# A change to a kernel

A Trainium2 kernel in raw Bass. Each change is traced through the code before it is run; then its result is given, and at the end why.

## The inputs

From the reference program:

~~~python
D_MODEL = 1024
BATCH = 1
SEQ = 256
DEPTH = 1
MEM_LEN = 256
EPS = 1e-6
D_FF = 2816
FFN_RES_WEIGHT = 0.5
CONV_A_WIDTH = D_MODEL
CONV_A_K = 3
SSM_D_INNER = 2 * D_MODEL
SSM_HEAD_DIM = 64
SSM_HEADS = SSM_D_INNER // SSM_HEAD_DIM
SSM_GROUPS = 4
SSM_STATE = 128
SSM_CONV_K = 4
SSM_CHUNK = 128
SSM_CONV_CH = SSM_D_INNER + 2 * SSM_GROUPS * SSM_STATE
XATTN_HEADS = 4
XATTN_HEAD_DIM = D_MODEL // XATTN_HEADS
XATTN_SCALE = 1.0 / math.sqrt(XATTN_HEAD_DIM)
IN_SIZES = (CONV_A_WIDTH, CONV_A_WIDTH, CONV_A_WIDTH,
            SSM_D_INNER, SSM_CONV_CH, SSM_HEADS,
            D_MODEL, D_MODEL)
D_IN_PROJ = sum(IN_SIZES)
IN_SPLITS = tuple(int(v) for v in np.cumsum(IN_SIZES)[:-1])
DEPTH_2 = 2
N_A_LAYERS = DEPTH_2 // 2
N_B_LAYERS = DEPTH_2 - N_A_LAYERS
GDN_HEADS = 6
GDN_DK = 128
GDN_DV = 128
GDN_QK_W = GDN_HEADS * GDN_DK
GDN_V_W = GDN_HEADS * GDN_DV
CONV_K = 4
CHUNK = 64
SWA_HEADS = 12
SWA_KV_HEADS = 2
SWA_DH = 64
SWA_GROUP = SWA_HEADS // SWA_KV_HEADS
def setup_inputs(seed=0):
    out = dict(first_inputs(seed))
    for name, value in second_inputs(seed + 1).items():
        if name != "x":
            out[name + "_2"] = value
    return out
def setup_inputs(seed=0):
    import zlib
    import numpy as np
    out = dict(_drawn_inputs(seed))
    spreads = {}
    factors = {'ffn1_norm': 3.738,
     'ssm_conv_b': 3.065,
     'ssm_d': 6.445,
     'ssm_norm': 4.315,
     'xattn_norm': 8.0,
     'mem_norm': 8.0,
     'ffn2_norm': 6.115,
     'ln_mix_2': 3.074,
     'ln_ffn_2': 2.882,
     'ln_mem_2': 8.0,
     'gdn_norm_2': 5.333,
     'swa_sinks_2': 43.401,
     'ln_kv_2': 8.0}
    for name, (base, spread) in spreads.items():
        noise = np.random.default_rng([zlib.crc32(name.encode()), seed]).standard_normal(out[name].shape)
        drawn = base * np.exp(spread * noise) if base else spread * noise
        out[name] = jnp.asarray(drawn.astype(out[name].dtype))
    for name, factor in factors.items():
        out[name] = (out[name] * factor).astype(out[name].dtype)
    return out
~~~

## The kernel

This version passes the check below. Parts that the changes do not touch are left out, as marked.

~~~python
from contextlib import ExitStack
import numpy as np
import concourse.bass as bass
from concourse import mybir
F32 = mybir.dt.float32
F32R = mybir.dt.float32r
I32 = mybir.dt.int32
ALU = mybir.AluOpType
ACT = mybir.ActivationFunctionType
AX = mybir.AxisListType
P = 128
S = 256
D = 1024
KT = D // P
# ... lines 15 to 93 left out
GAINS = ["ffn1_norm", "mix_norm", "mem_norm", "xattn_norm", "ffn2_norm", "ln_mem_2", "final_norm",
         "ln_mix_a", "ln_ffn_a", "ln_kv_2", "ln_mix_b", "ln_ffn_b", "ln_final_2"]
# ... lines 96 to 105 left out
NORM = {
    "mix": ("ffn0_down", "mix_norm"), "xattn": ("mix", "xattn_norm"), "ffn1": ("xo", "ffn2_norm"),
    "final": ("ffn1_down", "final_norm"), "mix_a": ("final", "ln_mix_a"), "ffn2": ("wo0", "ln_ffn_a"),
    "kv": ("ffn2_down", "ln_kv_2"), "ffn3": ("wo1", "ln_ffn_b"), "out": ("ffn3_down", "ln_final_2"),
# ... lines 110 to 113 left out
TURN = {n: i for i, n in enumerate([n for n in NORM if n != "final"])}
# ... lines 115 to 121 left out
def build(nc, x_in, mem_in, mem2_in, pos_in, w_in, par_in, ident_in, ones_in, tri_in, lvl_in, rope_in,
          band_in, out):
    ctx = ExitStack()
    with ctx:
# ... lines 126 to 134 left out
        u_hi = place("u_hi", [P, KT, S], F32R, 72)
        u_lo = place("u_lo", [P, KT, S], F32R, 80)
# ... lines 137 to 139 left out
        WB = HB + 44
# ... lines 141 to 152 left out
        xf = place("xf", [P, KT, S], F32, WB + 24)
        xn = place("xn", [P, 2, D], F32, WB + 8)
        turn_diag = place("turn_diag", [P, P], F32, WB + 8)
        junk = {n: place("junk", [P, D], F32, WB + {"xattn": 40, "ffn1": 32}.get(n, 16)) for n in STAT}
        gfin = place("gfin", [P, D], F32, WB + 20)
        gdiag = place("gdiag", [P, KT, P], F32, WB + 24)
        um_hi = place("um_hi", [P, KT, S], F32R, WB + 40)
        um_lo = place("um_lo", [P, KT, S], F32R, WB + 48)
        out_t = place("out_t", [P, KT, S], F32, WB + 24)
        sq_main = place("sq_main", [P, KT, S], F32, WB + 8)
        sq_mem = place("sq_mem", [P, KT, S], F32, WB + 16)
        mem_t = place("mem_t", [P, KT, S], F32, WB + 56)
        act_g = [place("act_g", [P, 2, S], F32, WB + 2 * i) for i in range(2)]
        hid = [place("hid", [P, 2, S], F32, WB + 4 + 2 * i) for i in range(2)]
        cv = place("cv", [P, KT, S], F32, WB)
        cc = place("cc", [P, KT, S], F32, WB + 8)
# ... lines 169 to 178 left out
        mm_hi = place("mm_hi", [P, KT, S], F32R, WB + 24)
        mm_lo = place("mm_lo", [P, KT, S], F32R, WB + 32)
        k_t = place("k_t", [P, KT, S], F32, WB + 16)
        v_n = place("v_n", [P, 2, D], F32, WB + 56)
        q_t = place("q_t", [P, KT, S], F32, WB)
# ... lines 184 to 234 left out
        bank = [ctx.enter_context(nc.psum_tensor(f"bank{i}", [P, 2, S], F32)) for i in range(8)]
        NB = 4
        FB = [2, 1, 0]
        TB = 3
        acs_dram = nc.dram_tensor("acs_scratch", [32, S], F32).ap()
        sems = {}
        def sem(name):
            if name not in sems:
                sems[name] = ctx.enter_context(nc.semaphore(name))
            return sems[name]
        raw_landed = [sem(f"raw_landed{i}") for i in range(RAW)]
        hi_made, split_done, piece_done, row_free = sem("hi_made"), sem("split_done"), sem("piece_done"), sem("row_free")
        unit_done, unit_free = sem("unit_done"), sem("unit_free")
        s0_done, acc_part, x_up, x_turned, x_in_done = sem("s0_done"), sem("acc_part"), sem("x_up"), sem("x_turned"), sem("x_in_done")
        n_sq, n_sd, n_rs, n_xn, n_t, n_hi, n_lo = [sem(f"norm_{s}") for s in ("sq", "sd", "rs", "xn", "t", "hi", "lo")]
        m_sq, m_sum, m_sd, m_rs, m_t, mem_hi, mem_lo = [sem(f"mem_{s}") for s in ("sq", "sum", "sd", "rs", "t", "hi", "lo")]
        for s in ("loaded_x0", "loaded_x1", "loaded_par", "loaded_const", "loaded_mem", "loaded_mem2", "loaded_lvl", "loaded_pos", "loaded_band",
                  "still_set", "first_low", "ffn_act", "ffn_t", "ffn_hi", "ffn_lo", "short_act", "short_cv", "conv_tap", "conv_first", "conv_act", "short_hi",
                  "short_lo", "row_step", "scratch", "bc_landed0", "bc_landed1", "seg", "seg_exp", "decay", "skip_x", "y_mm", "y_gated",
                  "g_sq", "g_ms", "g_rs", "z_tanh", "half_set", "g_n", "y_t", "y_hi", "y_lo", "mg_part", "merged", "mg_t", "m_hi", "m_lo", "at_score",
                  "at_max", "at_row", "at_exp", "at_den", "at_p", "at_hi", "sink_up", "band_up", "at_rec", "rope_cs", "zeroed", "mem_heads", "s_step", "gl_sq", "gl_sum",
                  "gl_root", "gl_rs", "picks", "pick_zero", "g_step", "gseg", "ex_done", "ex_free", "gexp", "gdecay", "lev_q", "full_zero", "full_diag", "vb_made", "eye_set", "o_eps", "go_ms", "mem_tree", "o_made", "o_used", "go_sq",
                  "go_sum", "go_root", "go_rs", "go_hi", "rope_tab", "rope_sin", "rope_t", "gain_diag", "out_made", "out_rest", "part_sq", "part_ms", "turn_diag",
                  "out_done"):
            sem(s)
        W = sems
        def bank_of(u):
            return bank[5 + u % 3]
        def done(stage, n=None):
            return P0[stage] + 2 * (NUM[stage] if n is None else n)
        def x_at(name, s):
            change = NORM[name][0]
            k = UPDATES.index(change)
            return 4 * k + (4 if s else 3 if KIND.get(change) == "proj" else 2)
        def stat_of(name, what):
            o = 6 * (STAT[name] % 2) + 2 * ("sum", "root", "rstd").index(what)
            return stats[:, o:o + 2]
        def turn_banks(name):
            if name in ("xattn", "ffn1", "ffn2", "ffn3", "mix_a", "out"):
                return [4, 5, 6, 7]
            g = G0[{"mix": "gate_a", "kv": "kv_v"}[name]]
            return [(g + 2) % 4, (g + 3) % 4, 4, 5]
        def proj_bank(name, s, p):
            if name == "wo1":
                return bank[(G0["mq1"] + s + p * (3 - 2 * s)) % 4]
            return bank[4 + 2 * s + p] if name == "mix" else bank[[FB[0], FB[2], FB[1], TB][2 * s + p]]
        def row_bank(r):
            if r >= G0["mq1"]:
                return bank[(G0["mq1"] + (r - G0["mq1"]) % 2) % 4] if r < G0["q1"] + 3 else bank[r % 4]
            return bank[r % 4]
        score_banks = [bank[G0["kv_v"] % 4], bank[G0["kv_k"] % 4], bank[4]]
        def y_bank(g, c):
# ... lines 287 to 292 stand in the diff
        ROW_STEPS = ["alog", "abs", "exp", "one", "ln", "den", "rec", "ratio", "log1p", "tiny", "sum", "dt", "la", "ones", "scan"]
        GDN_STEPS = ["zero", "bias"] + ROW_STEPS + ["bexp", "bone", "brec"]
        def chain(eng, s, steps, name, make):
            i = steps.index(name)
            if i:
                eng.wait_ge(s, i)
            make().then_inc(s, 1)
        def unit_of(stage, what, i):
            return U0[stage] + att_seq(len(HEADS[stage]), PER[stage]).index((what, i))
        def tail_unit(name):
            return U0["tail"] + TAIL.index(name)
        def memory_bank(i):
            return bank[(3, 4, 3, 0)[i]]
        def o_bank(n):
            return bank[(2, 3, 1, 0)[n]]
        def out_unit(stage, o):
            return unit_of(stage, "O", o)
        def run(steps):
            for _ in steps:
                pass
        def out_tile(stage, o):
            return o + 6 if stage == "matt0" or o < 2 else o - 2
        def stat(q, i):
            return small[:, 8 * q + 2 * (i % 4):8 * q + 2 * (i % 4) + 2]
        def flat(b):
            return b[:].rearrange("p a c -> p (a c)")
        def quads(b, n=4):
            return b[:].rearrange("p a (k c) -> p (a k) c", k=2)[:, 0:n, :]
        def four(t, k4, s):
            return t[:, 4 * k4:4 * k4 + 4, s * P:s * P + P]
        block = ctx.enter_context(nc.Block())
        @block.sync
        def _(sp):
            for q, (c, h) in enumerate(PIECES):
                if q in (1, 2):
                    a = slice(4 * q - 4, 4 * q)
                    sp.dma_start(xf[:, a, :], x_in[:, a, :]).then_inc(W[f"loaded_x{q - 1}"], 16)
                if q == 4:
                    sp.dma_start(ident[:], ident_in).then_inc(W["loaded_const"], 16)
                    sp.dma_start(ones[:], ones_in).then_inc(W["loaded_const"], 16)
                    sp.dma_start(tri[:], tri_in).then_inc(W["loaded_const"], 16)
                if q >= RAW:
# ... lines 335 to 343 stand in the diff
        def _(pool):
            def lows(a, n):
                for q in range(a, n):
                    pool.wait_ge(hi_made, q + 1)
                    nc.gpsimd.tensor_tensor(w_lo[:, q % RAW, :], raw[:, q % RAW, :],
                                            w_hi[:, q % HI, :].bitcast(F32), ALU.subtract).then_inc(split_done, 1)
            def group_rstd(g):
                a = slice(2 * g, 2 * g + 2)
                pool.wait_ge(W["g_sq"], 2 * g + 2)
                nc.gpsimd.tensor_scalar(ostat[:, 1, a], ostat[:, 0, a], 1.0 / 512, EPS, ALU.mult, ALU.add).then_inc(W["g_ms"], 1)
                pool.wait_ge(W["g_ms"], g + 1)
                nc.gpsimd.tensor_tensor(ostat[:, 2, a], ostat[:, 1, a], minus_half[:], ALU.pow).then_inc(W["g_rs"], 1)
            def first_low(q):
                pool.wait_ge(hi_made, q + 1)
                for k in range(4):
                    a = slice(k * S, k * S + S)
                    m = nc.gpsimd.tensor_tensor(w_lo[:, q, a], raw[:, q, a], w_hi[:, q, a].bitcast(F32), ALU.subtract)
                    m.then_inc(W["first_low"] if k < 3 else split_done, 1)
            def half_low(q):
                pool.wait_ge(hi_made, q + 1)
                for k in range(2):
                    a = slice(512 * k, 512 * k + 512)
                    m = nc.gpsimd.tensor_tensor(w_lo[:, q, a], raw[:, q, a], w_hi[:, q, a].bitcast(F32), ALU.subtract)
                m.then_inc(split_done, 1)
            first_low(0)
            first_low(1)
            half_low(2)
            pool.wait_ge(split_done, 4)
            half_low(4)
            half_low(5)
            lows(6, P0["z"] + 12)
            pool.wait_ge(W["half_set"], 1)
            for g in range(4):
                group_rstd(g)
            pool.wait_ge(split_done, P0["z"] + 28)
            lows(P0["z"] + 28, P0["wo0"] - 1)
            for n in range(3):
                pool.wait_ge(W["gexp"], n + 1)
                nc.gpsimd.tensor_tensor(gdec[:, 2 * n:2 * n + 2, :], gdec[:, 2 * n:2 * n + 2, :],
                                        tri[:].unsqueeze(1).to_broadcast([P, 2, 384]), ALU.mult).then_inc(W["gdecay"], 1)
            lows(P0["wo0"] - 1, P0["wo0"] + 4)
            lows(P0["wo0"] + 4, NPIECE)
        @block.tensor
        def _(pe):
            mm = nc.tensor.matmul
            def row_stage(name, hi, lo, ready=None, tiles=2, sub=None, halves=(0, 1)):
                j0, n = sub or (0, NUM[name])
                for j in range(j0, j0 + n):
                    b = row_bank(G0[name] + j)
                    if name == "q1" and j:
                        pe.wait_ge(row_free, G0[name] + j - 1)
# ... lines 395 to 410 left out
            def nat_piece(name, j, h, b, hi, lo, between=None, ready=None):
                q = P0[name] + 2 * j + h
                pe.wait_ge(split_done, q + 1)
                for s in range(2):
# ... lines 415 to 418 left out
                    for k in range(4):
# ... lines 420 to 422 left out
                        m = mm(b[:, s, :], lo[:, kt, a], w_hi[:, q % HI, c], start=False, stop=kt == KT - 1 and s == 1, skip_group_check=True)
                m.then_inc(piece_done, 1)
            def half_pair(b, hi, lo, s, q, ready=None):
                h = PIECES[q][1]
                for k in range(4):
# ... lines 428 to 434 left out
                    m = mm(b[:], lo[:, kt, a], w_hi[:, q % HI:q % HI + 2, c], start=False, stop=kt == KT - 1, skip_group_check=True)
# ... lines 436 to 483 left out
                        if d == 0:
                            pe.wait_ge(split_done, P0[name] + q + 1)
                        m = part(q, 0, d)
                    m.then_inc(acc_part, 1)
                for q in range(n - tail, n - 2):
                    part(q, 1, 0)
                    part(q, 1, 1).then_inc(piece_done, 1)
                if halfway and tail > 2:
                    halfway()
                part(n - 2, 1, 0)
                part(n - 1, 1, 0).then_inc(acc_part, 1)
                if halfway and tail == 2:
                    halfway()
                part(n - 2, 1, 1).then_inc(piece_done, 1)
                part(n - 1, 1, 1).then_inc(piece_done, 1)
            def proj_stage(name, hi, lo, ready, halfway=None, pairs=(0, 1)):
                for p in pairs:
                    for h, s in ((0, 0), (0, 1), (1, 0), (1, 1)) if p == 0 else ((0, 0), (1, 0), (0, 1), (1, 1)):
                        q = P0[name] + 4 * p + 2 * h
                        if s == 0:
                            pe.wait_ge(split_done, q + 2)
                        m = half_pair(proj_bank(name, s, p), hi, lo, s, q, ready if p == 0 else None)
                        if s:
                            m.then_inc(piece_done, 2)
                        elif h:
                            m.then_inc(acc_part, 1)
                        if halfway and (p, h, s) == (1, 0, 1):
                            halfway()
            def first_pair(name, hi, lo, kts, ready):
                for kt in kts:
                    q = P0[name] + 2 * (kt // 4)
                    if kt in (6, 0):
                        pe.wait_ge(split_done, q + 2)
                    c = slice(kt % 4 * S, kt % 4 * S + S)
                    for s in range(2):
                        ready(s, kt)
                        b, a = proj_bank(name, s, 0)[:], slice(s * P, s * P + P)
                        mm(b, hi[:, kt, a], w_hi[:, q % HI:q % HI + 2, c], start=kt == 6, stop=False)
                        mm(b, hi[:, kt, a], w_lo[:, q % RAW:q % RAW + 2, c], start=False, stop=False)
                        m = mm(b, lo[:, kt, a], w_hi[:, q % HI:q % HI + 2, c], start=False, stop=kt == 5)
                        if kt == 5 and s == 0:
                            m.then_inc(acc_part, 1)
                    if kt in (3, 5):
                        m.then_inc(piece_done, 2)
            def turn(name, s, src=x):
                i = TURN[name]
                if src is x:
                    pe.wait_ge(x_up, x_at(name, s))
                for k4 in range(2):
                    if src is not x:
                        pe.wait_ge(n_xn, XN0[name] + 2 * s + k4 + 1)
                    for kt in range(4 * k4, 4 * k4 + 4):
# ... lines 536 to 548 stand in the diff
                return lambda kt: pe.wait_ge(n_lo, 16 * SPL[name] + 8 + kt + 1)
            def mem_sum(k, sq, b):
                if k:
                    pe.wait_ge(m_sd, k)
                pe.wait_ge(W["mem_tree"], 3 * k + 3)
                mm(b[:, 0, :], ones[:], sq[:, 0, :], start=True, stop=True).then_inc(m_sum, 1)
            def start_unit(u):
                if u >= 3:
                    pe.wait_ge(unit_free, u - 2)
                return bank_of(u)
            def hid_turn(f, j):
                pe.wait_ge(row_free, G0[f"ffn{f}_up"] + 2 * j + 2)
                if 11 * f + j:
                    pe.wait_ge(W["ffn_lo"], 11 * f + j)
                for t in range(2):
                    for s in range(2):
                        m = nc.tensor.transpose(bank[TB][:, t, s * P:s * P + P], hid[j % 2][:, s, t * P:t * P + P], ident[:])
                m.then_inc(W["ffn_t"], 1)
            def ffn(f, between, ready, before_down=None, halfway=None, late=None):
                name = f"ffn{f}_up"
                if G0[name]:
                    pe.wait_ge(row_free, G0[name])
                for j in range(11):
                    by_halves = f and j == 0
                    if (f, j) == (0, 0):
                        for c in range(2):
                            first_piece(c, ready)
                        between(0)
                        between(1)
                    parts = ((0, 0), (1, 0), (0, 1), (1, 1)) if by_halves else ((0, 0), (0, 1), (1, 0), (1, 1))
                    for h, s in parts if f or j else parts[2:]:
                        q, r = P0[name] + 4 * j + 2 * h, 2 * j + s
                        if q and (by_halves or s == 0):
                            pe.wait_ge(split_done, q + 2)
                        if h == 0 and r >= 3:
                            pe.wait_ge(row_free, G0[name] + r - 2)
                        m = half_pair(bank[FB[r % 3]], u_hi, u_lo, s, q, ready if j == 0 else None)
                        if s:
                            m.then_inc(piece_done, 2)
                        elif h:
                            m.then_inc(s0_done, 1)
                        if f and j == 0 and h == 0:
                            between(s)
                        elif h == 0 and s:
                            hid_turn(f, j - 1)
                            if late and j == 9:
                                late()
                if before_down:
                    before_down()
                acc_stage(f"ffn{f}_down", lambda q: pe.wait_ge(W["ffn_lo"], 11 * f + q // 2 + 1),
                          lambda: hid_turn(f, 10), halfway, tail=2 if f == 1 else 5)
# ... lines 600 to 979 left out
            def half_tiles(s, kts):
                for kt in kts:
# ... lines 982 to 1025 left out
            for s in range(2):
                if s:
                    scaled_turn("kv", 0)
                for kt in range(KT):
# ... lines 1030 to 1033 left out
                    m = mm(b[:, s, :], h_lo[:, kt, a], w_hi[:, q % HI, c], start=False, stop=kt == KT - 1 and s == 1, skip_group_check=True)
# ... lines 1035 to 1085 left out
            def wo1_tiles(*kts):
                first_pair("wo1", h_hi, h_lo, kts, lambda s, kt: pe.wait_ge(unit_free, att2_unit("O", kt - 6 if kt >= 6 else kt + 2) + 1))
# ... lines 1088 to 1140 left out
        def _(act):
            fn = nc.scalar.activation
            def col(name, i=0, p0=0, p1=P):
                return par[p0:p1, PC[name] + i:PC[name] + i + 1]
# ... lines 1145 to 1165 left out
            def root(name, s=None):
                a = slice(0, 2) if s is None else slice(s, s + 1)
                act.wait_ge(n_sq, 2 * STAT[name] + (2 if s is None else s + 1))
                fn(stat_of(name, "root")[:, a], stat_of(name, "sum")[:, a], ACT.Sqrt, bias=col("eps"), scale=1.0 / D).then_inc(n_sd, 2 if s is None else 1)
            def last_square(name, k):
# ... lines 1171 to 1176 left out
                fn(mean, half, ACT.Identity, bias=col("eps"), scale=1.0 / D).then_inc(W["part_ms"], 1)
# ... lines 1178 to 1181 left out
                fn(stat_of(name, "root")[:, 1:2], stat_of(name, "sum")[:, 1:2], ACT.Sqrt, bias=mean, scale=1.0 / D).then_inc(n_sd, 1)
            def normalised(name, s):
                act.wait_ge(n_rs, 2 * STAT[name] + s + 1)
                for k4 in range(2):
                    a = slice(512 * k4, 512 * k4 + 512)
                    fn(xn[:, s, a], x[:, s, a], ACT.Identity, scale=stat_of(name, "rstd")[:, s:s + 1]).then_inc(n_xn, 1)
            def hi_part(name, s, gain, dst=u_hi, turn=None, fed_to=None):
                for kt in range(KT):
# ... lines 1190 to 1193 left out
                    elif kt % 4 == 0:
                        act.wait_ge(n_t, 4 * TURN[name] + 2 * s + kt // 4 + 1)
                    fn(dst[:, kt, s * P:s * P + P], turned(turn or name, s, kt), ACT.Identity, scale=col(gain, kt)).then_inc(n_hi, 1)
# ... lines 1197 to 1200 left out
            def mem_root(k, r, b):
                act.wait_ge(m_sum, k + 1)
                fn(r[:], b[:, 0, :], ACT.Sqrt, bias=col("eps"), scale=P / D).then_inc(m_sd, 1)
# ... lines 1204 to 1210 left out
            def ffn(f, early, before_down=None, beside=None):
                name, norm = f"ffn{f}_up", f"ffn{f}"
                def gate(j, s):
# ... lines 1214 to 1220 left out
                    fn(act_g[j % 2][:, s, :], bank[FB[r % 3]][:, 0, :], ACT.Silu,
                       scale=stat_of(norm, "rstd")[:, s:s + 1]).then_inc(W["ffn_act"], 1)
# ... lines 1223 to 1246 left out
                else:
                    after(d + 16)
                    feed(d + 24)
                    fn(warm[:, f:f + 1], col("eps"), ACT.Sqrt)
            def attention(stage, scale, probs):
# ... lines 1252 to 1261 left out
                for i, kind in enumerate(heads):
                    act.wait_ge(W["at_max"], h0 + i + 1)
                    for c in range(2):
                        m = fn(probs[i % 4][:, c, :], bank[i % 4][:, c, :], ACT.Exp, bias=stat(1, i)[:, c:c + 1], scale=scale,
                               accum_out=stat(2, i)[:, c:c + 1])
                        if kind == "s":
                            m = fn(stat(3, i)[:, c:c + 1], col("sinks", i - 4), ACT.Exp, bias=stat(1, i)[:, c:c + 1])
# ... lines 1269 to 1278 left out
            for kt in range(KT):
                if kt % 4 == 0:
                    act.wait_ge(W[f"loaded_x{kt // 4}"], 16)
                fn(u_hi[:, kt, :], xf[:, kt, :], ACT.Identity, scale=col("ffn1_norm", kt)).then_inc(n_hi, 2)
# ... lines 1283 to 1330 left out
            def conv(stage, wname, bname, dst, k, n, then=lambda j: None):
                def first(j):
# ... lines 1333 to 1337 left out
                    for t in range(2):
                        i = 2 * j + t
                        kw = {"bias": col(bname, i)} if bname else {}
                        m = fn(dst[:, i, :], bank[g % 4][:, t, :], ACT.Identity, scale=col(wname, k * i + k - 1), **kw)
# ... lines 1342 to 1354 left out
            def beside(j):
                r, steps = rows, ROW_STEPS
                if j == 1:
                    chain(act, W["row_step"], steps, "exp", lambda: fn(r[2][0:32, :], r[1][0:32, :], ACT.Exp, scale=-1.0))
# ... lines 1359 to 1369 left out
            chain(act, W["row_step"], ROW_STEPS, "alog", lambda: fn(rows[5][0:32, 0:1], col("a_log", 0, 0, 32), ACT.Exp))
            conv("xbc", "ssm_conv", "ssm_conv_b", xbc, 4, 12, beside)
            def evict(name, p, dst):
                for s in range(2):
# ... lines 1374 to 1377 left out
                    i = fn(dst[:, s, 512 * p:512 * p + 512], flat(bank[(G0[name] + 2 * p + s) % 4]), ACT.Tanh, scale=0.5)
# ... lines 1379 to 1382 left out
            def decays(hg):
# ... lines 1384 to 1393 left out
                m = fn(d[:], d[:], ACT.Exp, scale=-1.0)
# ... lines 1395 to 1403 left out
            def y_hi(g):
                for c in range(2):
                    act.wait_ge(W["y_t"], 2 * g + c + 1)
                    for t in range(4):
                        m = fn(h_hi[:, 4 * g + t, c * P:c * P + P], quads(y_bank(g, c))[:, t, :], ACT.Identity, scale=col("ssm_norm", 4 * g + t))
# ... lines 1409 to 1478 left out
            def mem2_sums(j):
                if j == 5:
                    mem_squares(1, sq_main)
                if j == 10:
                    for n in range(2):
                        act.wait_ge(unit_done, U0["gfin"] + n + 1)
                        fn(gfin[:, 512 * n:512 * n + 512], flat(bank_of(U0["gfin"] + n)), ACT.Copy, scale=float(P)).then_inc(unit_free, 1)
# ... lines 1486 to 1505 left out
            def l2(j):
# ... lines 1507 to 1513 left out
                if j == 1:
                    chain(act, W["g_step"], steps, "exp", lambda: fn(r[2][0:6, :], r[1][0:6, :], ACT.Exp, scale=-1.0))
                if j == 2:
                    chain(act, W["g_step"], steps, "ln", lambda: fn(r[3][0:6, :], r[1][0:6, :], ACT.Ln))
                if j == 5:
                    chain(act, W["g_step"], steps, "bexp", lambda: fn(r[6][32:38, :], r[4][32:38, :], ACT.Exp, scale=-1.0))
                if j == 7:
                    act.wait_ge(W["gl_sum"], 3)
                    fn(lrow[0:38, :], bank[NB][0:38, 0, :], ACT.Sqrt, bias=col("eps", 0, 0, 38)).then_inc(W["gl_root"], 1)
            after(P0["ba"] - 1)
            act.wait_ge(row_free, G0["ba"] + 1)
            chain(act, W["g_step"], GDN_STEPS, "alog", lambda: fn(grow[5][0:6, 0:1], col("gdn_a_log", 0, 0, 6), ACT.Exp))
# ... lines 1526 to 1537 left out
            def memory_exp(i):
                act.wait_ge(W["at_max"], HEAD0["matt0"] + i + 1)
                for c in range(2):
                    m = fn(pr_m[i][:, c, :], memory_bank(i)[:, c, :], ACT.Exp, bias=stat(1, i)[:, c:c + 1], scale=0.125,
# ... lines 1542 to 1547 left out
            for n in range(4):
                c, h0, b = n // 2, 3 * (n % 2), quads(bank[EXTRA_BANK["vb", n]])
                act.wait_ge(W["ex_done"], n + 1)
                for h in range(3):
                    at_beta = 64 * c + 32 + h0 + h
                    m = fn(vb[:, c, h0 + h, :], b[:, h, :], ACT.Copy, scale=cols[:].rearrange("p a h -> p (a h)")[:, at_beta:at_beta + 1])
# ... lines 1554 to 1572 left out
            def o_hi(n):
                u, c, g = tail_unit(f"N{n}"), n // 2, n % 2
                act.wait_ge(unit_done, u + 1)
                fn(u_hi[:, 3 * g:3 * g + 3, c * P:c * P + P], quads(bank_of(u), 3), ACT.Identity, scale=col("gdn_norm")).then_inc(W["go_hi"], 1)
# ... lines 1577 to 1607 left out
                fn(cs[:, 1, :], ang[3][:], ACT.Sin).then_inc(W["rope_sin"], 1)
                act.wait_ge(W["rope_tab"], 12)
                fn(cs[:, 0, :], ang[2][:], ACT.Sin).then_inc(W["rope_sin"], 1)
            ffn(2, ffn2_early, sines)
            square("kv", 0)
            root("kv", 0)
            normalised("kv", 0)
            after(P0["kv_v"] - 5)
            hi_part("kv", 0, "ln_kv_2", h_hi)
            after(P0["kv_v"] - 3)
            last_square("kv", 0)
            hi_part("kv", 1, "ln_kv_2", h_hi)
            after(P0["kv_v"] - 1)
            hi_part("mix_b", 0, "ln_mix_b", turn="kv")
            hi_part("mix_b", 1, "ln_mix_b", turn="kv")
            h2 = HEAD0["att2"]
            def normalise(i):
                act.wait_ge(W["at_rec"], i + 1)
                for c in range(2):
                    p = pr[i % 4][:, c, 0:P if i >= 4 and c == 0 else S]
                    m = fn(p, p, ACT.Identity, scale=stat(5, i)[:, c:c + 1])
                m.then_inc(W["at_p"], 1)
            def out_hi(o):
                u = att2_unit("O", o)
                act.wait_ge(unit_done, u + 1)
                fn(h_hi[:, out_tile("att2", o), :], bank_of(u)[:, 0, :], ACT.Copy).then_inc(W["at_hi"], 1)
            after(P0["q1"] + 1)
            for i in range(16):
                if i:
                    normalise(i - 1)
                act.wait_ge(W["at_max"], h2 + i + 1)
                for c in range(2):
                    n = P if i >= 4 and c == 0 else S
                    m = fn(pr[i % 4][:, c, 0:n], score_banks[i % 3][:, c, 0:n], ACT.Exp, bias=stat(1, i)[:, c:c + 1], scale=0.125,
                           accum_out=stat(2, i)[:, c:c + 1])
                if i >= 4:
                    m = fn(stat(3, i), stat(1, i), ACT.Exp, bias=col("sinks", i - 4))
                m.then_inc(W["at_exp"], 1)
                if i >= 4 and i % 2 == 0:
                    out_hi(i // 2 - 2)
                if i in (1, 3, 4, 7):
                    after(P0["q1"] + {1: 2, 3: 3, 4: 4, 7: 5}[i])
            normalise(15)
            out_hi(6)
            after(P0["wo1"] + 1)
            out_hi(7)
            after(P0["wo1"] + 3)
            square("ffn3", 0)
            hi_part("ffn3", 0, "ln_ffn_b", fed_to=P0["wo1"] + 5)
            def ffn3_early():
                square("ffn3", 1)
# ... lines 1659 to 1675 stand in the diff
            def col(name, i=0, p0=0, p1=P):
                return par[p0:p1, PC[name] + i:PC[name] + i + 1]
            def rstd(name, s=None):
                a = slice(0, 2) if s is None else slice(s, s + 1)
                dve.wait_ge(n_sd, 2 * STAT[name] + (2 if s is None else s + 1))
                v.reciprocal(stat_of(name, "rstd")[:, a], stat_of(name, "root")[:, a]).then_inc(n_rs, 2 if s is None else 1)
            def last_diag(name, k):
                rstd(name, 1)
                dve.wait_ge(n_rs, 2 * STAT[name] + 2)
                dve.wait_ge(n_t, 4 * TURN[name] + 2)
                v.tensor_scalar(turn_diag[:], ident[:], stat_of(name, "rstd")[:, 1:2], None, ALU.mult).then_inc(W["turn_diag"], 1)
            def lo_part(name, s, gain, hi=u_hi, lo=u_lo, turn=None):
                turn = turn or name
                a = slice(s * P, s * P + P)
                for kt in range(KT):
                    if kt % 4 == 0:
                        dve.wait_ge(n_hi, 16 * SPL[name] + 8 * s + kt + 4)
                    v.scalar_tensor_tensor(out=lo[:, kt, a], in0=turned(turn, s, kt), scalar=col(gain, kt), in1=hi[:, kt, a].bitcast(F32),
                                           op0=ALU.mult, op1=ALU.subtract).then_inc(n_lo, 1)
            def add(change, s, d, scale=1.0):
                name, k = change, UPDATES.index(change)
                if KIND[name] == "proj":
                    if s:
                        dve.wait_ge(piece_done, P0[name] + 4 * d + 4)
                    else:
                        dve.wait_ge(acc_part, A0[name] + d + 1)
                elif s and d:
                    dve.wait_ge(piece_done, done(name))
                else:
                    dve.wait_ge(acc_part, A0[name] + 2 * s + d + 1)
                a = slice(512 * d, 512 * d + 512)
                b = proj_bank(name, s, d) if KIND[name] == "proj" else bank[4 + 2 * s + d]
                v.scalar_tensor_tensor(out=x[:, s, a], in0=flat(b), scalar=scale, in1=x[:, s, a],
                                       op0=ALU.mult, op1=ALU.add).then_inc(x_up, 1)
            def hid_lo(f, j):
                dve.wait_ge(W["ffn_hi"], 11 * f + j + 1)
                a = slice(2 * j, 2 * j + 2)
                v.tensor_tensor(h_lo[:, a, :], bank[TB][:], h_hi[:, a, :].bitcast(F32), ALU.subtract).then_inc(W["ffn_lo"], 1)
            def ffn(f, before_down=None, beside=None):
                name, norm = f"ffn{f}_up", f"ffn{f}"
                if G0[name]:
                    dve.wait_ge(row_free, G0[name])
                for j in range(11):
                    if j:
                        hid_lo(f, j - 1)
                    if beside:
                        beside(j)
                    for s in range(2):
                        dve.wait_ge(W["ffn_act"], 22 * f + 2 * j + s + 1)
                        v.scalar_tensor_tensor(out=hid[j % 2][:, s, :], in0=bank[FB[(2 * j + s) % 3]][:, 1, :],
                                               scalar=stat_of(norm, "rstd")[:, s:s + 1], in1=act_g[j % 2][:, s, :],
                                               op0=ALU.mult, op1=ALU.mult).then_inc(row_free, 1)
# ... lines 1728 to 1734 left out
            def taps(stage, wname, dst, k, n, tap0, then=lambda j: None):
                cnt = tap0
                for j in range(n):
                    dve.wait_ge(W["conv_first"], (0 if stage == "xbc" else 12) + j + 1)
                    b = bank[(G0[stage] + j) % 4]
                    for d in range(1, k):
                        if d > 1:
                            dve.wait_ge(W["conv_tap"], cnt)
                        for t in range(2):
                            i = 2 * j + t
                            m = v.scalar_tensor_tensor(out=dst[:, i, d:S], in0=b[:, t, 0:S - d], scalar=col(wname, k * i + k - 1 - d),
# ... lines 1746 to 1781 left out
            def mem_norm(k, gain, sq, r, hi, lo):
# ... lines 1783 to 1786 left out
                for q in range(4):
                    for t in (2 * q, 2 * q + 1):
                        m = v.scalar_tensor_tensor(out=sq[:, t, :], in0=mem_t[:, t, :], scalar=col(gain, t), in1=r[:],
# ... lines 1790 to 1807 left out
            def attention(stage, scale, probs, pt):
                heads, per, h0 = HEADS[stage], PER[stage], HEAD0[stage]
                seq = att_seq(len(heads), per)
                def row_max(i):
# ... lines 1812 to 1814 left out
                    if heads[i] == "s":
                        v.tensor_scalar(stat(1, i), stat(0, i), small[:, 44 + i:45 + i], -scale, ALU.max, ALU.mult).then_inc(W["at_max"], 1)
                    else:
                        v.tensor_scalar(stat(1, i), stat(0, i), -scale, None, ALU.mult).then_inc(W["at_max"], 1)
# ... lines 1819 to 1860 left out
            for kt in range(KT):
                dve.wait_ge(n_hi, 2 * kt + 2)
                v.scalar_tensor_tensor(out=u_lo[:, kt, :], in0=xf[:, kt, :], scalar=col("ffn1_norm", kt), in1=u_hi[:, kt, :].bitcast(F32),
# ... lines 1864 to 1883 left out
            for j in range(4):
# ... lines 1885 to 1889 left out
                for t in (2 * j, 2 * j + 1):
                    m = v.tensor_scalar(cc[:, t, :], cv[:, t, :], col("conv_a", 3 * t + 2), None, ALU.mult)
                m.then_inc(W["short_cv"], 1)
                for d in (1, 2):
                    dve.wait_ge(W["short_cv"], 3 * j + d)
                    for t in (2 * j, 2 * j + 1):
                        m = v.scalar_tensor_tensor(out=cc[:, t, d:S], in0=cv[:, t, 0:S - d], scalar=col("conv_a", 3 * t + 2 - d),
# ... lines 1897 to 1914 left out
            v.tensor_scalar(rows[0][0:32, :], bank[G0["dt"] % 4][0:32, 0, :], col("dt_bias", 0, 0, 32), None, ALU.add).then_inc(row_free, 1)
# ... lines 1916 to 1963 left out
            def y_lo(g):
                for c in range(2):
                    dve.wait_ge(W["y_hi"], 2 * g + c + 1)
                    a = slice(c * P, c * P + P)
                    for t in range(4):
                        m = v.scalar_tensor_tensor(out=h_lo[:, 4 * g + t, a], in0=quads(y_bank(g, c))[:, t, :], scalar=col("ssm_norm", 4 * g + t),
# ... lines 1970 to 2060 left out
            for kt in range(KT):
                m = v.tensor_scalar(gdiag[:, kt, :], ident[:], col("final_norm", kt), None, ALU.mult)
# ... lines 2063 to 2093 left out
            chain(dve, W["g_step"], GDN_STEPS, "bias",
                  lambda: v.tensor_scalar(grow[0][0:6, :], b[0:6, 0, :], col("gdn_dt_bias", 0, 0, 6), None, ALU.add))
# ... lines 2096 to 2255 left out
            def o_lo(n):
# ... lines 2257 to 2259 left out
                v.scalar_tensor_tensor(out=u_lo[:, 3 * g:3 * g + 3, a], in0=quads(bank_of(u), 3), scalar=col("gdn_norm"),
# ... lines 2261 to 2287 left out
            def angles():
# ... lines 2289 to 2301 left out
                do(v.tensor_scalar(a1, a0, col("inv_freq"), None, ALU.mult))
# ... lines 2303 to 2376 left out
                    v.tensor_tensor(kz[0:64, 0, :, :], bank_of(u)[0:64], rtmp[0][0:64], ALU.add)
                    v.tensor_tensor(kz[64:P, 1, :, :], bank_of(u)[64:P], rtmp[0][64:P], ALU.add).then_inc(unit_free, 1)
                else:
                    v.tensor_tensor(q2[:, 2 * n - 2:2 * n, :], bank_of(u)[:], rtmp[0][:], ALU.add).then_inc(unit_free, 1)
            def probs_out(i):
                u = att2_unit("T", i)
                dve.wait_ge(unit_done, u + 1)
                n = 2 * S if i < 4 else 3 * P
                v.tensor_copy(flat(pt_s[i % 4])[:, 0:n], flat(bank_of(u))[:, 0:n]).then_inc(unit_free, 1)
            def out_lo(o):
                u, t = att2_unit("O", o), out_tile("att2", o)
                dve.wait_ge(W["at_hi"], OUT0["att2"] + o + 1)
                v.tensor_tensor(h_lo[:, t, :], bank_of(u)[:, 0, :], h_hi[:, t, :].bitcast(F32), ALU.subtract).then_inc(unit_free, 1)
            rope(0)
            dve.wait_ge(piece_done, done("mq1"))
            v.tensor_copy(mq1[:], row_bank(G0["mq1"])[:]).then_inc(row_free, 1)
            turned_out(0)
            rope(1)
            dve.wait_ge(W["sink_up"], 1)
            row_max(0)
            row_max(1)
            for i in range(16):
                reciprocal(i)
                if i >= 4 and i % 2 == 0:
                    out_lo(i // 2 - 2)
                if i == 0:
                    turned_out(1)
                else:
                    probs_out(i - 1)
                if i in (3, 7):
                    turned_out(2 if i == 3 else 3)
                if i == 6:
                    rope(3)
                if i + 2 < 16:
                    row_max(i + 2)
                if i == 2:
                    rope(2)
            out_lo(6)
            probs_out(15)
            out_lo(7)
            add("wo1", 0, 0)
            add("wo1", 1, 0)
            add("wo1", 0, 1)
            lo_part("ffn3", 0, "ln_ffn_b")
            add("wo1", 1, 1)
            lo_part("ffn3", 1, "ln_ffn_b")
            rstd("ffn3")
            ffn(3)
            add("ffn3_down", 0, 0)
            add("ffn3_down", 0, 1)
            rstd("out", 0)
# ... lines 2428 to 2436 stand in the diff
    tri = np.zeros((P, 384), np.float32)
    keep = (i[None, :] >= i[:, None]).astype(np.float32)
    tri[:, 0:P], tri[:, P:2 * P], tri[:, 2 * P:] = keep, 1.0, keep
    lvl = np.zeros((P, 7, P), np.float32)
    for n in range(7):
        k, c = i[:, None] >> n, i[None, :] >> n
        lvl[:, n, :] = (c % 2 == 1) & (k == c - 1)
    rot = np.zeros((P, P), np.float32)
    for o in (0, 64):
        for d in range(8):
            rot[o + d + 8, o + d] = -1.0
            rot[o + d, o + d + 8] = 1.0
    inv = np.zeros((P, 1), np.float32)
    freq = np.float32(500000.0) ** (-np.arange(0, 16, 2, dtype=np.float32) / np.float32(16))
    for o in (0, 64):
        inv[o:o + 8, 0] = freq
        inv[o + 8:o + 16, 0] = freq
    q = (np.arange(2)[None, :, None] * P + i[:, None, None])
    m = np.arange(S)[None, None, :]
    band = np.where((q - m >= 0) & (q - m < 128), 0.0, -1e30).astype(np.float32)
    return np.eye(P, dtype=np.float32), np.full((P, P), 1.0 / P, np.float32), tri, lvl, rot, inv, band
def _rows(w):
    n = w.shape[1] // S
    return w.reshape(KT, P, n, S).transpose(2, 1, 0, 3).reshape(n, P, CH)
def _accs(w):
    n = w.shape[0] // (2 * P)
    return w.reshape(n, 2, P, D).transpose(0, 2, 1, 3).reshape(n, P, CH)
def _pairs(a, b):
    a, b = _rows(a), _rows(b)
    return np.stack([a, b], 1).reshape(-1, P, CH)
def _cols(a):
    a = a.reshape(-1, a.shape[-1])
    return a.reshape(a.shape[0], -1, P).transpose(2, 1, 0).reshape(P, -1)
def _feat(a):
    return np.ascontiguousarray(a.T.reshape(KT, P, S).transpose(1, 0, 2))
def kernel(**inputs):
    import concourse.bacc as bacc
    from concourse.bass_utils import run_bass_kernel_spmd
    t = {k: np.asarray(a) for k, a in inputs.items()}
    ident, ones, tri, lvl, rot, inv, band = _constants()
    w = t["w_in"][0]
    o = np.cumsum([0, D, D, D, 2048, 3072, 32, D, D])
    a_b, a_c, a_v, wz, wx, wdt, wga, wgb = [w[:, o[i]:o[i + 1]] for i in range(8)]
    wdt = np.pad(wdt, ((0, 0), (0, S - 32)))
    g = t["gdn_w_in_2"][0]
    wba = np.zeros((D, S), np.float32)
    wba[:, 0:6], wba[:, 32:38] = g[:, 3078:3084], g[:, 3072:3078]
    q1 = t["swa_w_q_2"][0]
    kv = t["w_kv_2"]
    kdup = np.concatenate([kv[:, 0:64], kv[:, 0:64], kv[:, 64:128], kv[:, 64:128]], 1)
    mkv = t["w_mem_kv_2"]
# ... lines 2488 to 2525 left out
    out = nc.dram_tensor("out", (P, KT, S), F32, kind="ExternalOutput").ap()
# ... lines 2527 to 2530 left out
~~~

## The check

Each version is built for the chip and then run in the instruction-level simulator with its race detector on. The run must end, and the outputs must be finite and agree with the reference within bounds. A version can fail by a data race, a semaphore race, a deadlock, NaN or inf, wrong values, a read of memory that it has not written, or a refusal by the build. The simulator fills memory that was never written with NaN and refuses most reads of bytes that still belong to an earlier tile.

## Change 1, to the kernel above

~~~diff
--- before.py
+++ after.py
@@ -287,6 +287,8 @@
             return bank[4 + 2 * (g % 2) + c]
         def att2_unit(what, i):
             return U0["att2"] + ATT2.index((what, i))
+        def last_turned(kt):
+            return bank[(6, 7, 0, 1)[kt // 2]][:, 0, kt % 2 * P:kt % 2 * P + P]
         def turned(name, s, kt):
             b = bank[turn_banks(name)[2 * s + kt // 4]]
             return b[:].rearrange("p a (k c) -> p (a k) c", k=2)[:, kt % 4, :]
@@ -335,9 +337,9 @@
                     sp.wait_ge(piece_done, q - RAW + 1)
                 sp.dma_start(raw[:, q % RAW, :], w_in[c][:, 1024 * h:1024 * h + 1024]).then_inc(raw_landed[q % RAW], 16)
             for q in range(4):
-                sp.wait_ge(W["out_made"], 8 + 2 * q + 2 if q < 2 else 8)
-                if q >= 2:
-                    sp.wait_ge(W["out_rest"], 2 * q - 2)
+                sp.wait_ge(W["out_made"], 8 if q % 2 else 10 + q)
+                if q % 2:
+                    sp.wait_ge(W["out_rest"], q + 1)
                 sp.dma_start(out[:, 2 * q:2 * q + 2, :], out_t[:, 2 * q:2 * q + 2, :]).then_inc(W["out_done"], 16)
             sp.wait_ge(W["out_done"], 64)
         @block.gpsimd
@@ -536,13 +538,13 @@
                         m = nc.tensor.transpose(turned(name, s, kt), src[:, s, kt * P:kt * P + P], ident[:])
                     m.then_inc(n_t, 1)
             def scaled_turn(name, k):
-                i = TURN[name]
                 pe.wait_ge(x_up, x_at(name, 1))
                 pe.wait_ge(W["turn_diag"], k + 1)
-                for k4 in range(2):
-                    for kt in range(4 * k4, 4 * k4 + 4):
-                        m = mm(turned(name, 1, kt), x[:, 1, kt * P:kt * P + P], turn_diag[:], start=True, stop=True)
-                    m.then_inc(n_t, 1)
+                for kt in range(KT):
+                    o = last_turned(kt) if name == "out" else turned(name, 1, kt)
+                    m = mm(o, x[:, 1, kt * P:kt * P + P], turn_diag[:], start=True, stop=True)
+                    if name == "out" and kt % 2 or kt % 4 == 3:
+                        m.then_inc(n_t, 1)
             def split_ready(name):
                 return lambda s, kt: pe.wait_ge(n_lo, 16 * SPL[name] + 8 * s + kt + 1)
             def both_ready(name):
@@ -1659,17 +1661,21 @@
                 hi_part("ffn3", 1, "ln_ffn_b")
                 root("ffn3")
             ffn(3, ffn3_early)
-            def out_part(s, kts):
-                for kt in kts:
+            def first_out():
+                for kt in range(KT):
                     if kt % 4 == 0:
-                        act.wait_ge(n_t, 4 * TURN["out"] + 2 * s + kt // 4 + 1)
-                    fn(out_t[:, kt, s * P:s * P + P], turned("out", s, kt), ACT.Identity, scale=col("ln_final_2", kt)).then_inc(W["out_made"], 1)
+                        act.wait_ge(n_t, 4 * TURN["out"] + kt // 4 + 1)
+                    fn(out_t[:, kt, 0:P], turned("out", 0, kt), ACT.Identity, scale=col("ln_final_2", kt)).then_inc(W["out_made"], 1)
+            def last_out():
+                for kt in (0, 1, 4, 5):
+                    act.wait_ge(n_t, 4 * TURN["out"] + 2 + kt // 2 + 1)
+                    fn(out_t[:, kt, P:S], last_turned(kt), ACT.Identity, scale=col("ln_final_2", kt)).then_inc(W["out_made"], 1)
             square("out", 0)
             root("out", 0)
             normalised("out", 0)
-            out_part(0, range(8))
+            first_out()
             last_square("out", 1)
-            out_part(1, range(4))
+            last_out()
         @block.vector
         def _(dve):
             v = nc.vector
@@ -2428,9 +2434,9 @@
             add("ffn3_down", 1, 0)
             add("ffn3_down", 1, 1)
             last_diag("out", 1)
-            dve.wait_ge(n_t, 4 * TURN["out"] + 4)
-            for kt in range(4, KT):
-                v.tensor_scalar(out_t[:, kt, P:S], turned("out", 1, kt), col("ln_final_2", kt), None, ALU.mult).then_inc(W["out_rest"], 1)
+            for kt in (2, 3, 6, 7):
+                dve.wait_ge(n_t, 4 * TURN["out"] + 2 + kt // 2 + 1)
+                v.tensor_scalar(out_t[:, kt, P:S], last_turned(kt), col("ln_final_2", kt), None, ALU.mult).then_inc(W["out_rest"], 1)
     return nc
 def _constants():
     i = np.arange(P)
~~~

### Trace

1. Hunks in order.
 - New `last_turned(kt)`: bank (6,7,0,1)[kt//2], half 0, columns `kt % 2 * P` onward, 128 wide.
 - SP output loop: new thresholds on `out_made` and `out_rest`, same four DMAs of `out_t` pairs.
 - `scaled_turn`: drops the unused `i`. For "out" it writes to `last_turned` with four `n_t` increments; other names keep `turned(name, 1, kt)`.
 - ACT tail: `out_part` becomes `first_out` (8 tiles, s=0) and `last_out` (tiles 0, 1, 4, 5 of s=1).
 - DVE tail: tiles 2, 3, 6, 7 of s=1, with a wait on `n_t` per tile.

2. Does `last_turned` place every tile apart, and in bounds? kt=0: bank 6, columns 0:128. kt=1: bank 6, 128:256. kt=2, 3: bank 7. kt=4, 5: bank 0. kt=6, 7: bank 1. A bank is `[P, 2, S]` with S=256, so half 0 has exactly 256 columns. Each output is [128,128] fp32, 512 bytes, within one bank. The index form matches `bank_of(u)[:, 0, :]`. All eight places are distinct and legal for TensorE writes and ACT/DVE reads.

3. `n_t` increments. The condition `name == "out" and kt % 2 or kt % 4 == 3` parses as (out and odd) or (kt%4 is 3). For "kv": kt=3 and kt=7, two increments, as the old nested loop made. For "out": kt=1, 3, 5, 7, with kt=3 counted once, so four. Before it, the first half contributes two, as `last_diag` expects with `4 * TURN["out"] + 2`. With base B=4*TURN["out"], the values after each pair are B+3, B+4, B+5, B+6.
 Could the two extra increments disturb a later stage's count? "out" normalises after `ffn3_down`, the last stage, and the printed ACT and DVE programs end with it. No later `n_t` wait is left on either.

4. ACT waits. `first_out`: kt=0 waits B+1, kt=4 waits B+2, which are the increments of `turn` for s=0. `last_out`: kt=0 and 1 wait B+3, kt=4 and 5 wait B+5. DVE: kt=2, 3 wait B+4; kt=6, 7 wait B+6. Each threshold is the increment of the matmul that finishes the tile's own pair. Only PE increments `n_t`, and the Trainium skill's TensorE page has matmuls complete in program order, so the increment on the odd tile covers the even one as well.

5. Can two engines meet in one bank? Bank 6: PE writes tiles 0 and 1, then ACT reads at B+3; PE has moved to bank 7. Bank 7: PE, then DVE at B+4. Bank 0: PE, then ACT at B+5. Bank 1: PE, then DVE at B+6. No bank has both ACT and DVE as readers, and PE never returns to a bank after its increment. `first_out` reads banks 4 and 5, which this function does not touch for "out".

6. Bits in a shared bank: tile 1 in bank 6 has `start=True`, which clears the bank's has_written bits. The skill's PSUM page says it clears bits, not data, so tile 0 keeps its values; nothing accumulates since every matmul is start and stop.

7. Banks 6 and 7 before the write: they hold `ffn3_down` for s=1, read by `add("ffn3_down", 1, 0)` and `(1, 1)`. `pe.wait_ge(x_up, x_at(name, 1))` waits for 4k+4, the fourth add of that update (add order 0,0; 0,1; 1,0; 1,1). Closed.

8. Banks 0 and 1 are new targets, so who touched them last? `ffn(3)` uses `bank[FB[r % 3]]` with FB=[2,1,0]. The last rows are r=19 (19%3=1, bank 1), r=20 (bank 0) and r=21 (bank 2). ACT reads `[:, 0, :]` for the gate and increments `ffn_act`. DVE waits `ffn_act` at `22 * f + 2 * j + s + 1`, reads `[:, 1, :]`, and increments `row_free`. PE in `hid_turn(3, 10)` waits `row_free` at `G0["ffn3_up"] + 2*10 + 2`, i.e. all 22 rows, before the transposes that lead to the last down pieces.
 So ACT's gate read of bank 0 reaches PE through `ffn_act`, DVE and `row_free`. The same chain covers bank 1. Could PE reach `scaled_turn` without that call? `x_up` at its final value needs the last down pieces, which need `ffn_lo` 44, which needs the turned hidden tile 10. The reuse is ordered.

9. Does another printed instruction use banks 0 or 1 in the tail? `hid_turn` uses bank TB=3, the down accumulation banks 4 to 7, and `turned("out", 0, kt)` banks 4 and 5. The bodies of `acc_stage` and `last_square` are partly left out; the printed lines show nothing in banks 0 or 1.

10. Output loop. `out_made` reaches 8 after `first_out`, then 9 (tile 0), 10 (tile 1), 11 (tile 4), 12 (tile 5). q=0 waits 10: tiles 0, 1 complete in both halves. q=1 waits `out_made` 8 and `out_rest` 2: s=0 halves complete, and DVE's first two are tiles 2, 3. q=2 waits 12: tiles 4, 5. q=3 waits 8 and `out_rest` 4: tiles 6, 7. A lower threshold after a higher one is harmless. ACT alone raises `out_made` and DVE alone raises `out_rest`, so no foreign increment can satisfy a wait. Final `out_done` is 4*16=64.

11. `out_t` writers: ACT owns tiles 0, 1, 4, 5 in columns P:S and all tiles in 0:P; DVE owns 2, 3, 6, 7 in P:S. They are disjoint. Tiles 2 and 3 in P:S changed from ACT to DVE. Of the printed placements, their earlier tenants (`xf`, `gdiag`, `mm_hi`) belong to much earlier stages, and DVE writes only after B+4, which follows `turn_diag` and the s=0 transposes fed by ACT's `xn`. `xn`, `turn_diag` and `junk` for "out" lie at WB+8 to WB+20, below `out_t` at WB+24.

12. Cycle search. PE's `scaled_turn` waits on `x_up` and `turn_diag`. DVE's `last_diag` needs `n_sd` from ACT's `last_square`, which ACT issues before `last_out`, and B+2 from `turn`. ACT's `first_out` needs only B+2. DVE's tail no longer has the B+4 wait, replaced by B+4 and B+6, which PE posts unconditionally. No wait points backwards.

13. Values: both engines multiply the scaled transpose by `col("ln_final_2", kt)` with the same kt as the destination tile, so the tile mapping is intact.

14. The riskiest new access is PE writing banks 0 and 1, closed by `pe.wait_ge(row_free, G0[f"ffn{f}_up"] + 2 * j + 2)` in `hid_turn` at j=10. Counts, banks and output thresholds all agree, so the forecast is a pass; the residual risk is in the unprinted tail lines.

Verdict before the run: it passes the check (chance of passing: 93 in 100).

### Result

The version passed the check.

## Why change 1 passed

A near version failed with a data race:

~~~text
PsumBankConflict: PSUM bank conflict (core 0): Activation READ(bank6) and the earlier DVE READ(bank6) both use PSUM bank 6, partitions 0-31, and nothing orders them: the earlier instruction is DVE instruction #1012 and engine Activation is only synchronized with DVE instructions through #1010.
[cut]
~~~

From that version to this one:

~~~diff
--- before.py
+++ after.py
@@ -288,4 +288,6 @@
         def att2_unit(what, i):
             return U0["att2"] + ATT2.index((what, i))
+        def last_turned(kt):
+            return bank[(6, 7, 0, 1)[kt // 2]][:, 0, kt % 2 * P:kt % 2 * P + P]
         def turned(name, s, kt):
             b = bank[turn_banks(name)[2 * s + kt // 4]]
@@ -537,11 +539,11 @@
                     m.then_inc(n_t, 1)
             def scaled_turn(name, k):
-                i = TURN[name]
                 pe.wait_ge(x_up, x_at(name, 1))
                 pe.wait_ge(W["turn_diag"], k + 1)
-                for k4 in range(2):
-                    for kt in range(4 * k4, 4 * k4 + 4):
-                        m = mm(turned(name, 1, kt), x[:, 1, kt * P:kt * P + P], turn_diag[:], start=True, stop=True)
-                    m.then_inc(n_t, 1)
+                for kt in range(KT):
+                    o = last_turned(kt) if name == "out" else turned(name, 1, kt)
+                    m = mm(o, x[:, 1, kt * P:kt * P + P], turn_diag[:], start=True, stop=True)
+                    if name == "out" and kt % 2 or kt % 4 == 3:
+                        m.then_inc(n_t, 1)
             def split_ready(name):
                 return lambda s, kt: pe.wait_ge(n_lo, 16 * SPL[name] + 8 * s + kt + 1)
@@ -1660,14 +1662,19 @@
                 root("ffn3")
             ffn(3, ffn3_early)
-            def out_part(s, kts):
-                for kt in kts:
-                    act.wait_ge(n_t, 4 * TURN["out"] + 2 * s + kt // 4 + 1)
-                    fn(out_t[:, kt, s * P:s * P + P], turned("out", s, kt), ACT.Identity, scale=col("ln_final_2", kt)).then_inc(W["out_made"], 1)
+            def first_out():
+                for kt in range(KT):
+                    if kt % 4 == 0:
+                        act.wait_ge(n_t, 4 * TURN["out"] + kt // 4 + 1)
+                    fn(out_t[:, kt, 0:P], turned("out", 0, kt), ACT.Identity, scale=col("ln_final_2", kt)).then_inc(W["out_made"], 1)
+            def last_out():
+                for kt in (0, 1, 4, 5):
+                    act.wait_ge(n_t, 4 * TURN["out"] + 2 + kt // 2 + 1)
+                    fn(out_t[:, kt, P:S], last_turned(kt), ACT.Identity, scale=col("ln_final_2", kt)).then_inc(W["out_made"], 1)
             square("out", 0)
             root("out", 0)
             normalised("out", 0)
-            out_part(0, range(8))
+            first_out()
             last_square("out", 1)
-            out_part(1, (0, 1, 4, 5))
+            last_out()
         @block.vector
         def _(dve):
@@ -2429,6 +2436,6 @@
             last_diag("out", 1)
             for kt in (2, 3, 6, 7):
-                dve.wait_ge(n_t, 4 * TURN["out"] + 2 + kt // 4 + 1)
-                v.tensor_scalar(out_t[:, kt, P:S], turned("out", 1, kt), col("ln_final_2", kt), None, ALU.mult).then_inc(W["out_rest"], 1)
+                dve.wait_ge(n_t, 4 * TURN["out"] + 2 + kt // 2 + 1)
+                v.tensor_scalar(out_t[:, kt, P:S], last_turned(kt), col("ln_final_2", kt), None, ALU.mult).then_inc(W["out_rest"], 1)
     return nc
 def _constants():
~~~

The easiest place to break is the last half's split between ACT and DVE. The near version already gave ACT tiles `(0, 1, 4, 5)` and DVE `(2, 3, 6, 7)`, but both read `turned("out", 1, kt)`. `turn_banks("out")` is `[4, 5, 6, 7]`, so tiles 0 to 3 lie in bank 6 and tiles 4 to 7 in bank 7. ACT read tiles 0 and 1 while DVE read tiles 2 and 3 in bank 6. Each waited only for PE, not for the other. The message names this kind of pair: an Activation READ of bank 6 against DVE #1012, likely DVE's tile 2 or 3.

The rule comes from the message and from the Trainium skill's PSUM page, which agree: two engines on one bank and quadrant collide, reads against reads and disjoint columns included.

`bank[(6, 7, 0, 1)[kt // 2]]` gives each pair a bank of its own: ACT reads 6 and 0, DVE reads 7 and 1. The four `n_t` increments keep PE's write of a bank ahead of its reader. Banks 0 and 1 are free because `hid_turn(3, 10)` waits `row_free` for all 22 rows. The kernel before the change was protected by its split at tile 4, with ACT in bank 6 and DVE in bank 7.

On a chip. No chip run of this version is shown, and a pass in the simulator leaves that open.

The trace in hindsight. The forecast was right. Step 5 decided it, finding one reader engine per bank, with steps 2 to 4 supplying the placement and the counts. Step 8 closes the reuse of banks 0 and 1: rows 19 and 20 are their last users.
Step 12 is false in "no longer has the B+4 wait": for kt=2 the new wait is 2 + 1 + 1, still B+4, and kt=6 adds B+6. Its "posts unconditionally" is false too: PE posts B+4 and B+6 only after the `x_up` and `turn_diag` waits. Neither makes a cycle, since DVE supplies both before its tail.
Step 9 rested on left-out parts of `acc_stage` and `last_square`; the pass settles that doubt for the simulator.

To carry over. When output tiles are redistributed between ACT and DVE, list the PSUM bank of each tile and check that no bank has readers on both engines without an order between them, even for disjoint columns. When tiles move to other banks for this, trace the last reader of each newly used bank to a wait on PE.
